# A change to a kernel

A Trainium2 kernel in raw Bass. Each change is traced through the code before it is run; then its result is given, and at the end why.

## The inputs

From the reference program:

~~~python
D_MODEL = 1024
BATCH = 1
SEQ = 1024
DEPTH = 1
GRID_W = 64
CTX_LEN = 256
HY_WIDTH = 512
HY_ORDER = 2
HY_COLS = (HY_ORDER + 1) * HY_WIDTH
S5_WIDTH = 512
S5_GROUP = 16
S5_GROUPS = S5_WIDTH // S5_GROUP
S5_STATE = 64
MIX_WIDTH = HY_WIDTH + S5_WIDTH
IN_COLS = HY_COLS + S5_WIDTH
SHORT_CONV = 3
POS_EMB_DIM = 33
FILTER_WIDTH = 64
FILTER_OUT = HY_ORDER * 2 * HY_WIDTH
DECAY_FAST = 0.3
DECAY_SLOW = 1.5
DECAY_TARGET = 1e-2
N_EXPERTS = 16
EXPERT_FF = 2816
CAPACITY_FACTOR = 2
N_MOD = 6
NORM_EPS = 1e-6
kernel_name = "hybrid_hyena_s5_ec_dit_block"
~~~

The reference program's inputs, by name, type and shape:

~~~text
x: float32 [1, 1024, 1024]
c: float32 [1, 1024]
ctx: float32 [1, 256, 1024]
c_ctx: float32 [1024]
mod_w: float32 [1, 1024, 6144]
mod_b: float32 [1, 6144]
norm1_g: float32 [1, 1024]
norm2_g: float32 [1, 1024]
w_in: float32 [1, 1024, 2048]
w_out: float32 [1, 1024, 1024]
conv_w: float32 [1, 3, 1536]
conv_b: float32 [1, 1536]
hy_w1: float32 [1, 33, 64]
hy_b1: float32 [1, 64]
hy_freq: float32 [1, 2, 64]
hy_w2: float32 [1, 64, 64]
hy_b2: float32 [1, 64]
hy_w3: float32 [1, 64, 2048]
hy_b3: float32 [1, 2048]
hy_bias: float32 [1, 2, 512]
s5_lam_re: float32 [1, 2, 32, 64]
s5_lam_im: float32 [1, 2, 32, 64]
s5_log_step: float32 [1, 2, 32]
s5_b_re: float32 [1, 2, 32, 64, 16]
s5_b_im: float32 [1, 2, 32, 64, 16]
s5_c_re: float32 [1, 2, 32, 16, 64]
s5_c_im: float32 [1, 2, 32, 16, 64]
s5_d: float32 [1, 512]
s5_glu_w: float32 [1, 512, 512]
s5_glu_b: float32 [1, 512]
router_w: float32 [1, 1024, 16]
ex_w_gate: float32 [1, 16, 1024, 2816]
ex_w_up: float32 [1, 16, 1024, 2816]
ex_w_down: float32 [1, 16, 2816, 1024]
final_g: float32 [1024]
~~~

## The kernel

This version passes the check below. Parts that the changes do not touch are left out, as marked.

~~~python
import math
from contextlib import ExitStack
import concourse.bass as bass
import numpy as np
from concourse import mybir
F32 = mybir.dt.float32
F32R = mybir.dt.float32r
I32 = mybir.dt.int32
U32 = mybir.dt.uint32
ALU = mybir.AluOpType
ACT = mybir.ActivationFunctionType
AX = mybir.AxisListType
P = 128
D = 1024
SEQ = 1024
CTX = 256
TOK = CTX + SEQ
# ... lines 18 to 27 left out
XCH = SEQ // T
EPS = 1e-6
NE, FF, CAP = 16, 2816, 128
HALF = SEQ // 2
FEATS, FW = 33, 64
ROUND = 12582912.0
TURN = 6.2831845
INV_TURN = 1.0 / (2.0 * math.pi)
NEXP = 2 * (T + 1)
LAGS = (2 * T - 1) * NH
ROWS = {"c": (0, 8), "c_ctx": (8, 8), "norm1": (16, 8), "conv": (24, 36), "conv_b": (60, 12),
# ... lines 39 to 45 stand in the diff
        return m.reshape(4, P, -1).transpose(1, 0, 2)
    def blocks(mats):
        a = np.stack([tiles(m) for m in mats], 1)
# ... lines 49 to 61 stand in the diff
    fr = np.linspace(1e-4, bands - 1, bands)
    out["feats_t"] = np.concatenate([tt[None], np.cos(np.outer(fr, omega)), -np.sin(np.outer(fr, omega))]).astype(np.float32)
    deltas = np.abs(np.linspace(math.log(1e-2) / 0.3, math.log(1e-2) / 1.5, HY))
    out["decay"] = np.ascontiguousarray(np.exp(-np.outer(tt, deltas)).reshape(8, P, HY).transpose(1, 0, 2)).astype(np.float32)
    steps = np.concatenate([np.arange(T + 1), np.arange(T, -1, -1), np.arange(CH)])
    out["steps"] = np.tile(steps.astype(np.float32), (P, 1))
    out["identity"] = np.eye(P, dtype=np.float32)
# ... lines 69 to 78 left out
class Core:
    def __init__(self, nc, ctx, ins, consts, out):
# ... lines 81 to 83 left out
        self.ps = ctx.enter_context(nc.psum_tensor("psum", [P, 8, 512], F32))
        a = self.arena
        kb = 256
        def at(first, n, start=0):
            return a[:, int((start + first) * kb):int((start + first) * kb) + int(n * kb)]
        self.at = at
# ... lines 90 to 93 left out
        self.spec = at(88, 32).rearrange("p (a f c) -> p a f c", a=4, f=4)
        self.ring = at(120, 32).rearrange("p (s n) -> p s n", s=4)
# ... lines 96 to 118 left out
        self.spec_d = dram("scratch_spec", 2, 4, P, 2048)
        self.mod_d = dram("scratch_mod", 4, D)
        self.x1_d, self.x2_d = dram("scratch_x1", P, 8, HY), dram("scratch_x2", P, HQ, SEQ)
        self.z_u = nc.dram_tensor("scratch_u", (S5W, T, CH), F32).ap()
        self.z_y = nc.dram_tensor("scratch_y", (S5W, T, XCH), F32).ap()
        self.h2 = nc.dram_tensor("scratch_h2", (SEQ, D), F32).ap()
        self.moe = nc.dram_tensor("scratch_moe", (SEQ, D), F32).ap()
        self.stage_sems = []
    def over(self, name, first, n, dtype=F32R):
        return self.nc.alloc_sbuf_tensor_at(name, [P, n * 256], dtype, offset=self.base + first * 1024)[:, :]
# ... lines 129 to 136 left out
def prepare(k):
    nc, ps = k.nc, k.ps
    NC = 2 * PAIRS
    QA = 4
    NU, NSLOT = 24, 3
# ... lines 142 to 148 stand in the diff
    half = k.at(64, 4).rearrange("p (w c) -> p w c", w=2)
    fb = k.at(68, 8).rearrange("p (b w c) -> p b w c", b=2, w=2)
    ab = [k.at(at, 4).rearrange("p (w c) -> p w c", w=2) for at in (76, 140)]
    hid2 = k.at(80, 4)
    w3 = k.at(84, 8)
# ... lines 154 to 185 left out
    used, ev, tr, rowput, kload, kmm, kf, absd, summed, asum, accd, amm, afree, sdr, own, pown, hybin = (
        k.sem("a_" + n) for n in ("used", "ev", "tr", "rowput", "kload", "kmm", "kf", "abs", "summed", "asum", "acc", "amm", "afree", "sd", "own", "pown", "hyb"))
    aready, adone, cn, otd, epd, bdd, str_, lmm, sev, put_in, put_out, put_lw = (
        k.sem("s_" + n) for n in ("aready", "adone", "cneg", "ot", "ep", "bd", "tr", "lmm", "ev", "put_in", "put_out", "put_lw"))
    dmm, cp, done = (k.sem("d_" + n) for n in ("mm", "cp", "done"))
    wgot = [k.sem(f"a_w{s}") for s in range(NSLOT)]
    biasin = [k.sem(f"a_bias{s}") for s in range(2)]
    dgot = [k.sem(f"d_got{s}") for s in range(2)]
    sput = [k.sem(f"d_put{s}") for s in range(2)]
    row_banks = (6, 0)
    def table(eng, link, out, q, d, cre, cim, first, sign, s0, s1):
# ... lines 197 to 199 left out
        pr, pi = bcast(pre[:, cols, e], shape), bcast(pim[:, cols, e], shape)
# ... lines 201 to 204 left out
        eng.tensor_tensor(o[1], cr, pi, ALU.mult)
        eng.tensor_tensor(m0, ci, pi, ALU.mult)
        link(eng.tensor_tensor(m1, ci, pr, ALU.mult))
        eng.tensor_tensor(o[0], o[0], m0, ALU.subtract)
# ... lines 209 to 211 left out
    with nc.Block() as block:
        @block.sync
        def _(sp):
# ... lines 215 to 217 left out
            def unit(u):
                c4, kk = divmod(u, 8)
                if u >= NSLOT:
                    sp.wait_ge(used, u - NSLOT + 1)
                sp.dma_start(wbuf[:, u % NSLOT], wmod[:, kk, c4 * 2 * D:(c4 + 1) * 2 * D]).then_inc(wgot[u % NSLOT], 16)
# ... lines 223 to 227 left out
                for g in range(4):
                    n = c4 * 2 * D + g * 512
                    sp.dma_start(mod_rows[32 * g:32 * g + 1, c4 % 2, :], k.i["mod_b"][0:1, n:n + 512]).then_inc(biasin[c4 % 2], 16)
            def row_out(c4):
                sp.wait_ge(ev, c4 + 1)
# ... lines 233 to 245 stand in the diff
            rows_of("c", k.i["c"].rearrange("b (k p) -> (b k) p", p=P))
            rows_of("c_ctx", k.i["c_ctx"].rearrange("(k p) -> k p", p=P))
            rows_of("norm1", k.i["norm1_g"].rearrange("b (k p) -> (b k) p", p=P))
            rows_of("conv", k.i["conv_w"].rearrange("l w (k p) -> (l w k) p", p=P))
# ... lines 250 to 258 left out
            unit(0)
# ... lines 260 to 266 left out
            unit(1)
            unit(2)
            for u in range(3, 7):
                unit(u)
            dft(0)
            dft(1)
            bias(1)
            for u in range(7, 11):
                unit(u)
            hyb(0)
# ... lines 277 to 300 stand in the diff
        @block.gpsimd
        def _(pool):
            nc.gpsimd.memset(k.ones, 1.0).then_inc(ready, 1)
            pool.wait_ge(ready, 1)
# ... lines 305 to 329 left out
        def _(pe):
            def unit(u):
                c4, kk = divmod(u, 8)
                pe.wait_ge(wgot[u % NSLOT], 16 * (u // NSLOT + 1))
                if kk == 0 and c4:
                    pe.wait_ge(ev, c4)
                for g in range(4):
                    last = nc.tensor.matmul(ps[32 * g:32 * g + 32, 4, :], silu_c[:, kk, :], wbuf[:, u % NSLOT, g * 512:(g + 1) * 512], start=kk == 0, stop=kk == KD - 1)
                last.then_inc(used, 1)
# ... lines 339 to 346 left out
            def row_sums(order, j):
                pe.wait_ge(absd, 8 * order + j + 1)
                if order and j == 0:
                    pe.wait_ge(accd, 1)
                for w in range(2):
                    g = 2 * (j % 2) + w
                    last = nc.tensor.matmul(ps[32 * g:32 * g + 32, 5, :], k.ones[:, 0:32], ab[j % 2][:, w, :], start=j < 2, stop=j >= 6)
                last.then_inc(summed, 1)
            def column_sums(order):
                pe.wait_ge(accd, order + 1)
                pe.wait_ge(kf, 8 * order + 8)
                last = nc.tensor.matmul(ps[:, 6, :], sel, acc, start=True, stop=True)
                if order:
# ... lines 360 to 383 stand in the diff
                for i in range(4):
                    r, d = divmod(i, 2)
                    if i >= 2 or q:
                        pe.wait_ge(sev, 5 * q + max(i - 1, 0))
                    for a in range(QA):
                        last = nc.tensor.transpose(ps[:, 6 + i % 2, a * P:(a + 1) * P], ep[:, r, d, a, :], k.ident)
                    last.then_inc(str_, 1)
                pe.wait_ge(otd, q + 1)
                pe.wait_ge(bdd, q + 1)
                pe.wait_ge(sev, 5 * q + 3)
                o = [ps[32 * a:32 * a + 32, 6, 0:LAGS] for a in range(QA)]
                lhs = lambda r, d, a: bd[:, r, d * QA + a].rearrange("p w h -> p (w h)")
                for r in range(2):
                    for a in range(QA):
                        nc.tensor.matmul(o[a][:, 0:112], lhs(r, 1, a), ot[:, r, 1, a, NH:P], start=r == 0, stop=r == 1)
                for i, (r, d) in enumerate(((0, 0), (1, 0), (0, 1), (1, 1))):
                    for a in range(QA):
                        c = (ct[:, 0], cneg)[r]
                        nc.tensor.matmul(o[a][:, 112:128], lhs(r, d, a), c[:, d * PAIRS + QA * q + a, :], start=i == 0, stop=i == 3)
                for r in range(2):
                    for a in range(QA):
                        last = nc.tensor.matmul(o[a][:, 128:240], lhs(r, 0, a), ot[:, r, 0, a, 0:112], start=r == 0, stop=r == 1)
                last.then_inc(lmm, 1)
# ... lines 407 to 414 left out
            unit(0)
# ... lines 416 to 430 left out
            unit(1)
            pe.wait_ge(sine, 2)
            pe.wait_ge(kload, 48)
            for j in range(8):
# ... lines 435 to 437 left out
                if j:
                    row_sums(0, j - 1)
                unit(2 + j)
            pe.wait_ge(brawd, 1)
            pe.wait_ge(ev, 1)
            for b in range(4):
                last = nc.tensor.transpose(ps[:, 3, b * P:(b + 1) * P], mod_rows[:, 0, b * P:(b + 1) * P], k.ident)
# ... lines 445 to 464 stand in the diff
                if j:
                    row_sums(1, j - 1)
# ... lines 467 to 481 stand in the diff
            act.dma_start(feats, k.c["feats_t"]).then_inc(hload, 16)
            for i, src in enumerate((k.i["hy_b1"], k.i["hy_b2"], k.i["hy_freq"][0, 0:1], k.i["hy_freq"][0, 1:2])):
                act.dma_start(vec[:, i:i + 1], src.rearrange("l n -> n l")).then_inc(hload, 16)
            act.dma_start(w2, k.i["hy_w2"][0]).then_inc(hload, 16)
# ... lines 486 to 491 left out
            def absolute(order, j):
                n = 8 * order + j
                act.wait_ge(kf, n + 1)
                if n >= 2:
                    act.wait_ge(summed, n - 1)
                nc.scalar.activation(ab[j % 2], fb[:, j % 2], ACT.Abs).then_inc(absd, 1)
# ... lines 498 to 509 stand in the diff
                    act.wait_ge(str_, 4 * q + i + 1)
                    if q and i == 0:
                        act.wait_ge(put_in, 16 * q)
                    nc.scalar.activation(et[:, r, d], ps[:, 6 + i % 2, :].rearrange("p (a n) -> p a n", a=QA), ACT.Copy).then_inc(sev, 1)
                act.wait_ge(sev, 5 * q + 4)
                act.dma_start(k.s5_in[q], et.rearrange("p r d a n -> p (r d a n)")).then_inc(put_in, 16)
                act.wait_ge(lmm, q + 1)
                if q:
                    act.wait_ge(put_lw, 16 * q)
                nc.scalar.activation(lw, ps[:, 6, 0:LAGS], ACT.Copy).then_inc(sev, 1)
                act.wait_ge(sev, 5 * q + 5)
                act.dma_start(k.s5_local[QA * q:QA * q + QA].rearrange("a w n -> (a w) n"), lw).then_inc(put_lw, 16)
# ... lines 522 to 524 left out
            nc.scalar.activation(k.at(178.5, 4), ps[:, 2:4, :].rearrange("p b n -> p (b n)"), ACT.Copy).then_inc(brawd, 1)
            act.wait_ge(aready, 1)
            nc.scalar.activation(dt, lt[:, 64:96], ACT.Exp).then_inc(adone, 1)
            for j in range(8):
# ... lines 529 to 531 left out
                    nc.scalar.activation(sc[0], sc[0], ACT.Exp).then_inc(adone, 1)
                if j == 4:
                    act.wait_ge(aready, 3)
                    nc.scalar.activation(sc[1], sc[1], ACT.Sin, scale=TURN)
                    nc.scalar.activation(sc[2], sc[2], ACT.Sin, scale=TURN).then_inc(adone, 1)
# ... lines 537 to 556 stand in the diff
        def _(dve):
            link = Links(dve, own)
            def hidden(layer):
                dve.wait_ge(hmm, layer + 1)
                z = ps[0:FW, 6:8, :].rearrange("p b n -> p (b n)")
                link(ts(hid0, z, vec[:, layer:layer + 1], vec[:, 4 + layer:5 + layer], ALU.add, ALU.mult))
                link(ts(hid1, hid0, ROUND, ROUND, ALU.add, ALU.subtract))
                tt(hid1, hid0, hid1, ALU.subtract).then_inc(hready, 1)
            def kernel_rows(order, j):
# ... lines 566 to 575 left out
                tt(sd[:, 0, j, :], fw, bw, ALU.add)
                tt(sd[:, 1, j, :], bw, fw, ALU.subtract).then_inc(kf, 1)
            def add_bias_tap(order):
# ... lines 579 to 583 left out
                tt(sd[0:1, 0, 0, :], sd[0:1, 0, 0, :], t, ALU.add).then_inc(sdr, 1)
                if order == 0:
                    nc.vector.reciprocal(k.inv_row, ps[:, 6, :]).then_inc(afree, 1)
                else:
                    nc.vector.reciprocal(k.inv_col, ps[:, 7, 0:HQ]).then_inc(afree, 1)
            def mod_row(c4):
                dve.wait_ge(used, 8 * c4 + 8)
# ... lines 591 to 607 stand in the diff
                table(nc.vector, link, ep, q, d, bbar[:, 0], bbar[:, 1], (T + 2, 0), 1, t3, t4)
                if d:
                    nc.vector.tensor_copy(t3[:, 0:1], t4[:, 0:1]).then_inc(epd, 1)
            def diagonals(q):
                if q:
# ... lines 613 to 630 left out
            def steps1():
                for s in (sc[1], sc[2]):
                    link(ts(pre, s, ROUND, ROUND, ALU.add, ALU.subtract))
                    link(tt(s, s, pre, ALU.subtract))
                ts(w0, tau, float(T), None, ALU.mult).then_inc(aready, 1)
                dve.wait_ge(aready, 3)
                link(ts(w1s, w0, ROUND, ROUND, ALU.add, ALU.subtract))
                tt(k.tau8, w0, w1s, ALU.subtract)
# ... lines 639 to 644 left out
            def factors():
# ... lines 646 to 653 left out
                link(tt(q1, q1, w1s, ALU.subtract))
# ... lines 655 to 660 left out
            def scaled_inputs():
# ... lines 662 to 667 left out
                tt(bbar[:, 0], bbar[:, 0], sb[0], ALU.subtract)
# ... lines 669 to 700 left out
                kernel_rows(0, j)
                if j == 1:
                    dve.wait_ge(ctd, 1)
                if j in extras:
                    extras[j]()
# ... lines 706 to 745 stand in the diff
    NQ, A = 8, 2
    C, G = 2 * A, 2 * A
    chunks = [12, 13, 14, 15, 4, 5, 6, 7, 8, 9, 10, 11, 0, 1, 2, 3]
    NCT = len(chunks)
    units = [(n, s) for s in (2, 0, 1) for n in range(3)] + [(3, s) for s in (2, 0, 1)] + [(n, s) for n in range(4, NCT) for s in range(2)]
# ... lines 751 to 764 left out
    x_high, x_low = (k.over(f"p_x{n}", 48 + 32 * i, 32).rearrange("p (k t) -> p k t", k=KD) for i, n in enumerate(("high", "low")))
    c_high, c_low = (k.over(f"p_c{n}", 112 + 8 * i, 8).rearrange("p (k t) -> p k t", k=KD) for i, n in enumerate(("high", "low")))
# ... lines 767 to 802 left out
    with nc.Block() as block:
        @block.sync
        def _(sp):
# ... lines 806 to 891 left out
            sp.dma_start(k.ring[:, 0, :], k.c["dft_signal"][0].rearrange("p m k n -> p (m k n)")).then_inc(pre, 16)
# ... lines 893 to 899 left out
        def _(pe):
# ... lines 901 to 907 left out
            def product(i):
# ... lines 909 to 915 left out
                high, low = (c_high, c_low) if s == 2 else (x_high, x_low)
                for kk in range(KD):
                    nc.tensor.matmul(o, whigh[n % NW][:, kk], high[:, kk, t], start=kk == 0, stop=False)
                    nc.tensor.matmul(o, whigh[n % NW][:, kk], low[:, kk, t], start=False, stop=False)
# ... lines 920 to 930 left out
            def states(q):
# ... lines 932 to 937 left out
                for c in range(C):
                    d, a = divmod(c, A)
# ... lines 940 to 991 left out
        def _(act):
# ... lines 993 to 1001 left out
            def scaled(n):
# ... lines 1003 to 1005 left out
                nc.scalar.activation(xn[:, n % 2, :], xin[:, n % NX, :], ACT.Copy, scale=k.rstd[:, n:n + 1]).then_inc(norm, 1)
            def high_tile(n):
                act.wait_ge(ev, n + 1)
                high = c_high if n < 2 else x_high
                nc.scalar.activation(high[:, :, columns_of(n)], h[:, n % 2], ACT.Copy).then_inc(hhi, 1)
            def high_part(n):
# ... lines 1012 to 1014 left out
                nc.scalar.activation(whigh[n % NW], wraw[n % NW], ACT.Copy).then_inc(whi, 1)
            def middle(i):
# ... lines 1017 to 1024 left out
                elif 11 <= n < 15:
                    act.wait_ge(x2o[n - 11], 16)
                elif n == 15:
# ... lines 1028 to 1030 left out
            def keep(m):
# ... lines 1032 to 1036 left out
                nc.scalar.activation(k.v[:, 4 * r:4 * r + 4, q * P:(q + 1) * P], ps[:, turn_bank(m), :].rearrange("p (j c) -> p j c", j=4), ACT.Copy).then_inc(vev, 1)
            def sines(q):
                cos, sin = cs[q % 4]
                act.wait_ge(angs, q + 1)
                nc.scalar.activation(sin, sin, ACT.Sin, scale=TURN).then_inc(sins, 1)
                act.wait_ge(angc, q + 1)
                nc.scalar.activation(cos, cos, ACT.Sin, scale=TURN).then_inc(sins, 1)
            def states(q):
# ... lines 1045 to 1049 left out
                for c in range(C):
                    act.wait_ge(smm, q * C + c + 1)
                    nc.scalar.activation(bre[:, c, :], ps[:, 4 + c % 2, 0:CH], ACT.Copy)
                    nc.scalar.activation(bim[:, c, :], ps[:, 4 + c % 2, CH:2 * CH], ACT.Copy).then_inc(sev, 1)
            def outputs(q):
# ... lines 1055 to 1057 left out
                nc.scalar.activation(ys[q % 2].rearrange("p (a w) j -> p w a j", w=2), ps[:, 6:8, 0:A * P].rearrange("p w (a j) -> p w a j", a=A), ACT.Copy).then_inc(oev, 1)
# ... lines 1059 to 1091 left out
            sines(0)
            for i in range(7, len(units)):
# ... lines 1094 to 1097 left out
                if i == 8:
                    sines(1)
                if i == 9:
                    sines(2)
                if i >= 11 and i - 11 in range(0, 15, 3):
                    sines(3 + (i - 11) // 3)
# ... lines 1104 to 1111 left out
        def _(pool):
            for n in range(NT):
                high, low = (c_high, c_low) if n < 2 else (x_high, x_low)
                t = columns_of(n)
                pool.wait_ge(hhi, n + 1)
                nc.gpsimd.tensor_tensor(low[:, :, t], h[:, n % 2], high[:, :, t].bitcast(F32), ALU.subtract).then_inc(hlo, 1)
        flat = lambda x: x.rearrange("p c j -> p (c j)")
        @block.vector
        def _(dve):
# ... lines 1121 to 1138 left out
            def low_part(n):
                dve.wait_ge(whi, n + 1)
                tt(wlow[n % NW], wraw[n % NW], whigh[n % NW].bitcast(F32), ALU.subtract).then_inc(wlo, 1)
# ... lines 1142 to 1159 left out
            def keep(m):
                q, r = divmod(m, 2)
# ... lines 1162 to 1166 left out
            def unit(i):
                if i < 12:
                    inputs(i)
                else:
                    neighbours(i)
                if i - 1 in ends and ends[i - 1] + NW < NCT:
                    low_part(ends[i - 1] + NW)
                for m in turns.get(i, []):
                    if m < 8:
                        keep(m)
            def angles(q):
                cos, sin = cs[q % 4]
                if q == 3:
                    dve.wait_ge(uout[2], 16)
                for d in range(2):
                    cols = slice(d * PAIRS + A * q, d * PAIRS + A * q + A)
                    link(tt(sin[:, A * d:A * d + A, :], bcast(k.tau8[:, cols], [P, A, CH]), k.steps[:, NEXP:NEXP + CH].unsqueeze(1).to_broadcast([P, A, CH]), ALU.mult))
                link(ts(turn_t, sin, ROUND, ROUND, ALU.add, ALU.subtract))
                link(tt(sin, sin, turn_t, ALU.subtract))
                ts(cos, sin, 0.25, None, ALU.add).then_inc(angs, 1)
                dve.wait_ge(angs, q + 1)
                link(ts(turn_t, cos, ROUND, ROUND, ALU.add, ALU.subtract))
                tt(cos, cos, turn_t, ALU.subtract).then_inc(angc, 1)
# ... lines 1190 to 1195 left out
            def turn_in(q):
                cos, sin = cs[q % 4]
# ... lines 1198 to 1204 left out
                tt(t1, bre, cos, ALU.mult)
                tt(t3, bim, sin, ALU.mult)
                tt(t2, bim, cos, ALU.mult)
                link(tt(t4, bre, sin, ALU.mult))
                tt(t1, t1, t3, ALU.add)
                link(tt(t2, t2, t4, ALU.subtract))
# ... lines 1211 to 1215 left out
            def turn_back(q):
                cos, sin = cs[q % 4]
                (bre, bim), (t1, t2) = bu[q % 2], t12[q % 2]
                tt(t1, bre, cos, ALU.mult)
                tt(t3, bim, sin, ALU.mult)
                tt(t2, bre, sin, ALU.mult)
                link(tt(t4, bim, cos, ALU.mult))
                tt(t1, t1, t3, ALU.subtract)
# ... lines 1224 to 1237 left out
            unit(0)
            unit(1)
            evacuate(4)
            unit(2)
# ... lines 1242 to 1244 left out
            unit(3)
# ... lines 1246 to 1249 left out
            unit(4)
# ... lines 1251 to 1253 left out
            unit(5)
            unit(6)
            unit(7)
            angles(1)
            unit(8)
            factors(0)
            angles(2)
            for q in range(NQ):
                i = 8 + 3 * q
                turn_in(q)
                unit(i + 1)
                scans(q)
                turn_back(q)
                unit(i + 2)
# ... lines 1268 to 1271 left out
                unit(i + 3)
            for i in range(33, len(units)):
                unit(i)
def long_convs(k):
    nc, ps = k.nc, k.ps
    g = k.at(48, 32).rearrange("p (a f c) -> p a f c", a=4, f=4)
    half = k.at(152, 8).rearrange("p (b w c) -> p b w c", b=2, w=2)
# ... lines 1279 to 1281 left out
    ring = [k.sem(f"l_ring{s}") for s in range(4)]
    sgot = [k.sem(f"l_spec{f}") for f in range(4)]
    mm, cp, own, done, inv, fin = (k.sem("l_" + n) for n in ("mm", "cp", "own", "done", "inv", "fin"))
# ... lines 1285 to 1287 left out
    with nc.Block() as block:
        @block.sync
        def _(sp):
            def signal(f):
                sp.dma_start(k.ring[:, f, :], k.c["dft_signal"][f].rearrange("p m k n -> p (m k n)")).then_inc(ring[f], 16)
            def inverse(i):
                sp.dma_start(k.ring[:, i, :], k.c["dft_inverse"][i].rearrange("p k n -> p (k n)")).then_inc(ring[i], 16)
            def spectra(order, f):
                sp.dma_start(k.spec[:, :, f, :], k.spec_d[order, f].rearrange("p (a c) -> p a c", a=4)).then_inc(sgot[f], 16)
# ... lines 1297 to 1302 left out
            for i in range(4):
                sp.wait_ge(mm, i + 1)
                inverse(i)
                if i:
                    sp.wait_ge(done, i)
                    spectra(1, i - 1)
            sp.wait_ge(done, 4)
# ... lines 1310 to 1324 left out
            sp.wait_ge(done, 8)
# ... lines 1326 to 1330 left out
        def _(pe):
            def forward(order, f, mats):
                m = k.ring[:, f, :].rearrange("p (m k n) -> p m k n", m=4, k=4)
                for mat in mats:
                    for kk in range(4):
                        last = nc.tensor.matmul(ps[:, bank(order, f) + mat, :], m[:, mat, kk, :], k.v[:, 4 * (mat % 2) + kk, :], start=kk == 0, stop=kk == 3)
                return last
            def backward(order, n, kks):
                par, tile = divmod(n, 4)
                for cs in range(2):
                    m = k.ring[:, 2 * par + cs, :].rearrange("p (k n) -> p k n", k=4)
# ... lines 1342 to 1346 left out
            for order in range(2):
                loads = 16 * (2 * order)
                for f in range(4):
                    if order or f:
                        pe.wait_ge(ring[f], loads + 16 if f or not order else 32)
                    if f >= 2:
                        pe.wait_ge(done, 4 * order + f - 1)
# ... lines 1354 to 1360 left out
                pe.wait_ge(done, 4 * order + 3)
                pe.wait_ge(ring[0], loads + 16)
                pe.wait_ge(ring[1], loads + 32)
                for n in range(4):
                    backward(order, n, (0, 1, 2))
                pe.wait_ge(done, 4 * order + 4)
                for n in range(4):
                    par, tile = divmod(n, 4)
                    for cs in range(2):
                        m = k.ring[:, cs, :].rearrange("p (k n) -> p k n", k=4)
# ... lines 1371 to 1374 left out
                pe.wait_ge(ring[2], loads + 32)
                pe.wait_ge(ring[3], loads + 32)
# ... lines 1377 to 1380 left out
        def _(act):
            for order in range(2):
                for f in range(4):
                    i = 4 * order + f
                    act.wait_ge(mm, i + 1)
                    if i >= 2:
                        act.wait_ge(done, i - 1)
                    b = bank(order, f)
                    nc.scalar.activation(half[:, f % 2, 0, :], ps[:, b + 1, :], ACT.Copy)
                    nc.scalar.activation(half[:, f % 2, 1, :], ps[:, b + 3, :], ACT.Copy).then_inc(cp, 1)
# ... lines 1391 to 1395 left out
            for kk in (3, 0, 1):
                nc.scalar.activation(k.w_high[kk], k.wo[:, kk, :], ACT.Copy).then_inc(whi, 1)
            for q in range(4):
                act.wait_ge(fin, 13 + q)
                nc.scalar.activation(k.x_high[q], k.x2t[:, q, :], ACT.Copy).then_inc(xhi, 1)
        @block.vector
        def _(dve):
            link = Links(dve, own)
            tt = nc.vector.tensor_tensor
            def combine(order, f):
                i = 4 * order + f
                dve.wait_ge(cp, i + 1)
                dve.wait_ge(sgot[f], 16 * order + 16)
                b = bank(order, f)
                co, so = half[:, f % 2, 0, :], half[:, f % 2, 1, :]
                re, um, reb, umb = (u[:, i, :] for i in range(4))
                tt(re, ps[:, b, :], co, ALU.add)
                tt(umb, ps[:, b, :], co, ALU.subtract)
                tt(um, ps[:, b + 2, :], so, ALU.add)
                link(tt(reb, ps[:, b + 2, :], so, ALU.subtract))
                for bar, (a, m) in enumerate(((re, um), (reb, umb))):
                    kre, kim = k.spec[:, 2 * bar, f, :], k.spec[:, 2 * bar + 1, f, :]
                    t0, t1, t2, t3 = (u[:, 4 + i, :] for i in range(4))
                    tt(t0, a, kre, ALU.mult)
                    tt(t1, m, kim, ALU.mult)
                    tt(t2, m, kre, ALU.mult)
                    link(tt(t3, a, kim, ALU.mult))
                    tt(a, t0, t1, ALU.add)
                    link(tt(m, t2, t3, ALU.subtract))
                if order == 1 and f == 0:
                    dve.wait_ge(inv, 8)
                tt(g[:, 0, f, :], re, umb, ALU.add)
                tt(g[:, 1, f, :], um, reb, ALU.add)
                tt(g[:, 2, f, :], re, umb, ALU.subtract)
                tt(g[:, 3, f, :], um, reb, ALU.subtract).then_inc(done, 1)
                dve.wait_ge(done, i + 1)
            def gated(n):
                par, tile = divmod(n, 4)
# ... lines 1434 to 1436 left out
            def low_weights(i, kk):
                dve.wait_ge(whi, i + 1)
                tt(k.w_low[kk], k.wo[:, kk, :], k.w_high[kk].bitcast(F32), ALU.subtract).then_inc(wlo, 1)
            def low_rows(q):
                dve.wait_ge(xhi, q + 1)
                tt(k.x_low[q], k.x2t[:, q, :], k.x_high[q].bitcast(F32), ALU.subtract).then_inc(xlo, 1)
            for f in range(4):
                combine(0, f)
# ... lines 1445 to 1448 left out
            for f in range(4):
                combine(1, f)
# ... lines 1451 to 1468 left out
def output_and_route(k):
    nc, ps = k.nc, k.ps
# ... lines 1471 to 1476 left out
    y_high, y_low = ([k.over(f"g_y{n}{q}", at + 4 * q, 4) for q in range(4)] for n, at in (("high", 16), ("low", 56)))
# ... lines 1478 to 1494 left out
    with nc.Block() as block:
# ... lines 1496 to 1516 left out
        def _(act):
            nc.scalar.activation(w_high[2], wo[:, 2, :], ACT.Copy).then_inc(whi, 1)
            r = ROWS["glu_b"][0]
            for n in range(8):
                q, h = divmod(n, 2)
# ... lines 1522 to 1525 left out
            for q in range(4):
                act.wait_ge(fin, 2 * q + 2)
                nc.scalar.activation(y_high[q], y5[:, q, :], ACT.Copy).then_inc(yhi, 1)
                nc.scalar.activation(w_high[4 + q], wo[:, 4 + q, :], ACT.Copy).then_inc(whi, 1)
            def squares(n):
                m, h = divmod(n, 2)
# ... lines 1532 to 1540 left out
            def turned(m):
# ... lines 1542 to 1544 left out
                nc.scalar.activation(h2t, ps[:, 0:2, :].rearrange("p b n -> p (b n)"), ACT.Copy).then_inc(tev, 1)
# ... lines 1546 to 1555 left out
        def _(pool):
            for i, kk in enumerate((2, 4, 5, 6, 7)):
                pool.wait_ge(whi, i + 1)
                nc.gpsimd.tensor_tensor(w_low[kk], wo[:, kk, :], w_high[kk].bitcast(F32), ALU.subtract).then_inc(wlo, 1)
        @block.tensor
        def _(pe):
            def products(n, tiles):
                m, h = divmod(n, 2)
# ... lines 1564 to 1585 left out
            for n in range(8):
                q, h = divmod(n, 2)
# ... lines 1588 to 1618 left out
        def _(dve):
            link = Links(dve, own)
            for n in range(8):
                q, h = divmod(n, 2)
# ... lines 1623 to 1626 left out
            for q in range(4):
                dve.wait_ge(yhi, q + 1)
                nc.vector.tensor_tensor(y_low[q], y5[:, q, :], y_high[q].bitcast(F32), ALU.subtract).then_inc(ylo, 1)
            dve.wait_ge(xg, 32)
            def residual(n):
                m, h = divmod(n, 2)
# ... lines 1633 to 1666 left out
            nc.vector.tensor_tensor(lg, z, bcast(mx, [P, 8, NE]), ALU.subtract).then_inc(ex, 1)
# ... lines 1668 to 1685 left out
            nc.vector.tensor_scalar(ib, both[:, 3, 1], float(HALF), None, ALU.add)
# ... lines 1687 to 1690 left out
            link(nc.vector.tensor_tensor(ia, ia, ib, ALU.subtract))
# ... lines 1692 to 1694 left out
class Weights:
# ... lines 1696 to 1699 left out
    NS, NHI = 6, 3
# ... lines 1701 to 1723 left out
def experts(k):
    nc, ps = k.nc, k.ps
# ... lines 1726 to 1729 left out
    low = [k.over(f"w_low{s}", 16 * s, 16) for s in range(NS)]
# ... lines 1731 to 1742 left out
    used, hi_done, lo_done, idxr, gat, xtr, xev, silu, amul, atr, ahi, alo, yev, put, spared = (
        k.sem("e_" + n) for n in ("used", "high", "low", "idx", "gather", "xtr", "xev", "silu", "amul", "atr", "ahi", "alo", "yev", "put", "spared"))
# ... lines 1745 to 1753 left out
    with nc.Block() as block:
# ... lines 1755 to 1791 left out
        def _(pe):
# ... lines 1793 to 1807 left out
            def products(e, last_e):
                pe.wait_ge(xev, e + 1)
                for n in range(UNITS):
                    pe.wait_ge(lo_done, e * UNITS + n + 1)
                    h, l = high[n % NHI], low[n % NS]
# ... lines 1813 to 1826 left out
                    else:
# ... lines 1828 to 1831 left out
                        for i in range(tiles[d]):
                            f = 4 * d + i
                            a = slice(f * P, (f + 1) * P)
                            for x, m, first in ((at_h, h, True), (at_h, l, False), (at_l, h, False)):
                                for half in range(2):
                                    last = nc.tensor.matmul(ps[:, 6 + half, :], x[:, a], m[:, i * D + half * 512:i * D + (half + 1) * 512],
# ... lines 1838 to 1848 left out
        def _(act):
            def high_part(e, n):
# ... lines 1851 to 1853 left out
                nc.scalar.activation(high[n % NHI][:, 0:w], raw[n % NS][:, 0:w], ACT.Copy).then_inc(hi_done, 1)
            def high_tokens(e):
                act.wait_ge(xtr, e + 1)
                nc.scalar.activation(xt_h, ps[:, 4:6, :].rearrange("p b n -> p (b n)"), ACT.Copy).then_inc(xhi, 1)
            def step(e, last_e):
                for n in range(UNITS):
                    if n + 2 < UNITS:
                        high_part(e, n + 2)
                    elif not last_e:
                        high_part(e + 1, n + 2 - UNITS)
                    if n % 4 == 2 and n < DOWN:
                        c, w = n // 4, chunks[n // 4][1]
                        act.wait_ge(used, multiplied(e, n - 1))
                        if c:
                            act.wait_ge(amul, e * NCW + c)
                        nc.scalar.activation(sg[:, 0:w], two(0, w), ACT.Silu).then_inc(silu, 1)
                    if n % 4 == 1 and 5 <= n <= DOWN + 1:
                        c = n // 4 - 1
                        act.wait_ge(atr, e * NCW + c + 1)
                        nc.scalar.activation(at_h[:, at_cols(c)], two(4, chunks[c][1]), ACT.Copy).then_inc(ahi, 1)
                    if n == XT_AT + 1 and not last_e:
                        high_tokens(e + 1)
# ... lines 1876 to 1878 left out
            experts_of(act, step)
        @block.vector
        def _(dve):
            def low_part(e, n):
                dve.wait_ge(hi_done, e * UNITS + n + 1)
                w = elements(n)
                nc.vector.tensor_tensor(low[n % NS][:, 0:w], raw[n % NS][:, 0:w], high[n % NHI][:, 0:w].bitcast(F32), ALU.subtract).then_inc(lo_done, 1)
            def low_tokens(e):
                dve.wait_ge(xhi, e + 1)
                nc.vector.tensor_tensor(xt_l, ps[:, 4:6, :].rearrange("p b n -> p (b n)"), xt_f, ALU.subtract).then_inc(xev, 1)
            def step(e, last_e):
                for n in range(UNITS):
                    if n + 1 < UNITS:
                        low_part(e, n + 1)
                    elif not last_e:
                        low_part(e + 1, 0)
                    if n and n % 4 == 0 and n <= DOWN:
                        c, w = n // 4 - 1, chunks[n // 4 - 1][1]
                        dve.wait_ge(silu, e * NCW + c + 1)
                        dve.wait_ge(used, multiplied(e, n - 1))
                        if c:
                            dve.wait_ge(atr, e * NCW + c)
                        nc.vector.tensor_tensor(act_[:, 0:w], sg[:, 0:w], two(2, w), ALU.mult).then_inc(amul, 1)
                    if n % 4 == 1 and 5 <= n <= DOWN + 1:
                        c = n // 4 - 1
                        dve.wait_ge(ahi, e * NCW + c + 1)
                        nc.vector.tensor_tensor(at_l[:, at_cols(c)], two(4, chunks[c][1]), at_f[:, at_cols(c)], ALU.subtract).then_inc(alo, 1)
                    if n == XT_AT + 1 and not last_e:
                        low_tokens(e + 1)
                dve.wait_ge(used, multiplied(e, UNITS - 1))
                dve.wait_ge(idxr, 2 * e + 1)
                nc.vector.scalar_tensor_tensor(ye, ps[:, 6:8, :].rearrange("p b n -> p (b n)"), k.gate_t[:, which(e)], k.bc[:, k.G2, :], ALU.mult, ALU.mult).then_inc(yev, 1)
# ... lines 1911 to 1913 left out
            experts_of(dve, step)
# ... lines 1915 to 1950 left out
def build(nc, ins, consts, out, until=99):
    with ExitStack() as ctx:
# ... lines 1953 to 1957 left out
        k.x_high, k.x_low = ([k.over(f"g_x{n}{q}", at + 4 * q, 4) for q in range(4)] for n, at in (("high", 112), ("low", 32)))
# ... lines 1959 to 1969 left out
def kernel(**inputs):
# ... lines 1971 to 1976 left out
    for name in _INS:
        a = _np.ascontiguousarray(inputs[name])
        arrays[f"in_{name}"] = a
        ins[name] = nc.dram_tensor(f"in_{name}", a.shape, _mybir.dt.from_np(a.dtype), kind="ExternalInput").ap()
    for name, a in shape_constants().items():
        arrays[f"const_{name}"] = a
        consts[name] = nc.dram_tensor(f"const_{name}", a.shape, _mybir.dt.from_np(a.dtype), kind="ExternalInput").ap()
    out = nc.dram_tensor("out", (1, SEQ, D), _mybir.dt.float32, kind="ExternalOutput").ap()
# ... lines 1985 to 1987 left out
~~~

## The check

Each version is built for the chip and then run in the instruction-level simulator with its race detector on. The run must end, and the outputs must be finite and agree with the reference within bounds. A version can fail by a data race, a semaphore race, a deadlock, NaN or inf, wrong values, a read of memory that it has not written, or a refusal by the build. The simulator fills memory that was never written with NaN and refuses most reads of bytes that still belong to an earlier tile. The race detector takes semaphore waits and drains, with what follows from them, as order. Queue order serves between TensorE's matmuls and transposes, except in the row-tile case below; on another engine it does not order a compute instruction's write after an earlier compute instruction's read, whatever the distance. It also counts as data races, when nothing orders them, two engines on one PSUM bank and 32-partition quadrant, reads included; two matmuls from different row tiles of one tiling mode into one bank and quadrant; and two Pool instructions in which different Q7 cores both read or both write the same 16 partitions, the cores being counted from each operand's start partition. A wait on an engine's compute instruction covers its earlier compute instructions. Most reads of SBUF or PSUM bytes last written under another tensor's name are refused, padding included.

## Change 1, to the kernel above

~~~diff
--- before.py
+++ after.py
@@ -39,7 +39,8 @@
         "d": (72, 4), "glu_b": (76, 4), "mod_b": (80, 16)}
 NROWS = 96
 def shape_constants():
-    f = np.arange(HALF, dtype=np.float64)
+    low = np.arange(HALF // 2, dtype=np.float64)
+    f = np.concatenate([low, HALF - 1 - low])
     tp = np.arange(HALF, dtype=np.float64)
     out = {}
     def tiles(m):
@@ -49,13 +50,16 @@
         return np.ascontiguousarray(a.reshape(P, 4, 4, 4, P).transpose(3, 0, 1, 2, 4)).astype(np.float32)
     def ang(shift):
         return [2 * np.pi * np.outer(2 * tp + par + shift, f + 0.5) / (2 * SEQ) for par in range(2)]
-    even, odd = ang(0.0)
-    out["dft_filter"] = blocks([np.cos(even), np.cos(odd), np.sin(even), np.sin(odd)])
+    quarter = [2 * np.pi * np.outer(4 * low + r, low + 0.5) / (2 * SEQ) for r in range(4)]
+    cos, sin = ([fn(a) for a in quarter] for fn in (np.cos, np.sin))
+    mats = np.stack([sin[0], sin[2], sin[1], sin[3], cos[1], -cos[3], cos[0], cos[2], cos[1], cos[3], sin[1], -sin[3]])
+    mats = mats.reshape(2, 6, 2, P, 2, P).transpose(4, 0, 3, 1, 2, 5)
+    out["dft_filter"] = np.ascontiguousarray(mats.reshape(4, P, 6, 2, P)).astype(np.float32)
     even, odd = ang(0.5)
     out["dft_signal"] = blocks([np.cos(even), np.cos(odd), np.sin(even), np.sin(odd)])
     inv = [fn(a).T / SEQ for a in (even, odd) for fn in (np.cos, np.sin)]
     out["dft_inverse"] = np.ascontiguousarray(np.stack([tiles(m) for m in inv])).astype(np.float32)
-    t = np.concatenate([np.arange(0, SEQ, 2), np.arange(1, SEQ, 2)])
+    t = np.concatenate([np.arange(r, SEQ, 4) for r in range(4)])
     tt = np.linspace(0.0, 1.0, SEQ, dtype=np.float32)[t].astype(np.float64)
     bands = (FEATS - 1) // 2
     omega = 2.0 * np.pi * t / SEQ
@@ -142,7 +146,8 @@
     tt, ts, stt = nc.vector.tensor_tensor, nc.vector.tensor_scalar, nc.vector.scalar_tensor_tensor
     sd = k.greg.rearrange("p (w j c) -> p w j c", w=2, j=8)
     ring = k.at(32, 16).rearrange("p (s n) -> p s n", s=2)
-    spec = k.at(48, 16).rearrange("p (s a c) -> p s a c", s=2, a=4)
+    spec = [k.at(48, 16).rearrange("p (s a c) -> p s a c", s=2, a=4)] * 3 + [k.at(84, 16).rearrange("p (s a c) -> p s a c", s=2, a=4)]
+    even_p, even_m = ([k.at(at, 2) for at in ats] for ats in ((72, 76), (74, 78)))
     raw = k.at(48, 8)
     hid0, hid1 = (k.at(56 + 4 * i, 4)[0:FW, :] for i in range(2))
     feats = k.at(64, 4)[0:FEATS, :]
@@ -233,13 +238,15 @@
                 for g in range(4):
                     r, h = divmod(4 * (c4 - 1) + g, 2)
                     sp.dma_start(k.mod_d[r:r + 1, h * 512:h * 512 + 512], mod_rows[32 * g:32 * g + 1, c4 % 2, :]).then_inc(rowput, 16)
-            def dft(g):
-                if g >= 2:
-                    sp.wait_ge(dmm, 2 * (g - 2) + 2)
-                sp.dma_start(ring[:, g % 2, :], k.c["dft_filter"][g % 4].rearrange("p m k n -> p (m k n)")).then_inc(dgot[g % 2], 16)
-            def spec_out(g):
-                sp.wait_ge(done, 2 * g + 2)
-                sp.dma_start(k.spec_d[g // 4, g % 4], spec[:, g % 2].rearrange("p a c -> p (a c)")).then_inc(sput[g % 2], 16)
+            def dft(h):
+                if h >= 2:
+                    sp.wait_ge(dmm, 3 * (h - 2) + 3)
+                sp.dma_start(ring[:, h % 2, 0:1536], k.c["dft_filter"][h % 4].rearrange("p m k n -> p (m k n)")).then_inc(dgot[h % 2], 16)
+            def spec_out(i):
+                order, g = divmod(i, 2)
+                sp.wait_ge(done, 6 * i + 6)
+                for s in (1, 0):
+                    sp.dma_start(k.spec_d[order, 2 * s + g], spec[i][:, s].rearrange("p a c -> p (a c)")).then_inc(sput[s], 16)
             def hyb(order):
                 sp.wait_ge(absd, 8 * order + 7)
                 sp.dma_start(fb[0:1, 0, 0, :], k.i["hy_bias"][0, order:order + 1, :]).then_inc(hybin, 16)
@@ -277,24 +284,29 @@
             unit(11)
             unit(12)
             bias(2)
-            for g in range(4):
-                unit(13 + 2 * g)
-                if g < 2:
-                    dft(g + 2)
-                spec_out(g)
-                if g < 3:
-                    unit(14 + 2 * g)
+            unit(13)
+            dft(2)
+            unit(14)
+            unit(15)
+            dft(3)
+            unit(16)
+            spec_out(0)
+            unit(17)
+            unit(18)
             row_out(1)
             dft(4)
+            unit(19)
+            unit(20)
             dft(5)
-            for u in range(20, NU):
+            spec_out(1)
+            for u in range(21, NU):
                 unit(u)
             hyb(1)
             row_out(2)
-            for g in range(4, 8):
-                if g + 2 < 8:
-                    dft(g + 2)
-                spec_out(g)
+            dft(6)
+            dft(7)
+            spec_out(2)
+            spec_out(3)
             for s in range(2):
                 sp.wait_ge(sput[s], 64)
             sp.wait_ge(rowput, 128)
@@ -360,24 +372,20 @@
                     for q in range(HQ):
                         last = nc.tensor.matmul(ps[:, 7, q:q + 1], acc[:, q * P:(q + 1) * P], sel[:, 0:1], start=True, stop=True)
                 last.then_inc(amm, 1)
-            def matrix(g, mat):
-                m = ring[:, g % 2, :].rearrange("p (m k n) -> p m k n", m=4, k=4)
-                for kk in range(4):
-                    last = nc.tensor.matmul(ps[:, mat, :], m[:, mat, kk, :], sd[:, mat // 2, 4 * (mat % 2) + kk, :], start=kk == 0, stop=kk == 3)
-                return last
-            def sines(g, between=None):
-                pe.wait_ge(dgot[g % 2], 16 * (g // 2 + 1))
-                if g:
-                    pe.wait_ge(done, 2 * g - 1)
-                matrix(g, 2)
-                if between:
-                    between()
-                matrix(g, 3).then_inc(dmm, 1)
-            def cosines(g):
-                if g:
-                    pe.wait_ge(done, 2 * g)
-                matrix(g, 0)
-                matrix(g, 1).then_inc(dmm, 1)
+            def step(i):
+                h, s = i // 3, i % 6
+                pe.wait_ge(dgot[h % 2], 16 * (h // 2 + 1))
+                if i >= 3:
+                    pe.wait_ge(done, i - 2)
+                m = ring[:, h % 2, 0:1536].rearrange("p (m k n) -> p m k n", m=6, k=2)
+                seq = sd[:, 0 if s >= 3 else 1]
+                for b in range(2):
+                    r = 2 * b + (1 if s % 3 else 0)
+                    o = ps[:, 1 + s % 3 if s % 3 else b, :]
+                    for kk in range(2):
+                        last = nc.tensor.matmul(o, m[:, 2 * (s % 3) + b, kk, :], seq[:, 2 * r + kk, :],
+                                                start=kk == 0 and (b == 0 or s % 3 == 0), stop=kk == 1 and (b == 1 or s % 3 == 0))
+                last.then_inc(dmm, 1)
             def quarter(q):
                 pe.wait_ge(afree, q // 2 + 1)
                 pe.wait_ge(epd, q + 1)
@@ -445,20 +453,22 @@
             last.then_inc(tr, 1)
             pe.wait_ge(kf, 8)
             pe.wait_ge(colsd, 3)
-            sines(0, lambda: row_sums(0, 7))
+            step(0)
+            row_sums(0, 7)
+            unit(10)
+            step(1)
             column_sums(0)
-            unit(10)
+            unit(11)
+            step(2)
             pe.wait_ge(sdr, 1)
-            cosines(0)
-            unit(11)
-            for g in range(1, 4):
-                sines(g)
-                unit(10 + 2 * g)
-                cosines(g)
-                unit(11 + 2 * g)
-                if g % 2:
-                    quarter(g // 2)
-            pe.wait_ge(done, 8)
+            units_at = {3: 12, 4: 13, 6: 14, 7: 15, 9: 16, 10: 17}
+            for i in range(3, 12):
+                step(i)
+                if i in units_at:
+                    unit(units_at[i])
+                if i % 6 == 5:
+                    quarter(i // 6)
+            pe.wait_ge(done, 12)
             pe.wait_ge(sev, 10)
             for j in range(8):
                 kernel_rows(1, j)
@@ -467,15 +477,18 @@
                 if j < 6:
                     unit(18 + j)
             pe.wait_ge(kf, 16)
-            sines(4, lambda: row_sums(1, 7))
+            step(12)
+            row_sums(1, 7)
+            step(13)
             column_sums(1)
+            step(14)
             pe.wait_ge(sdr, 2)
-            cosines(4)
-            for g in range(5, 8):
-                sines(g)
-                cosines(g)
-                if g % 2:
-                    quarter(g // 2)
+            step(15)
+            step(16)
+            quarter(2)
+            for i in range(17, 24):
+                step(i)
+            quarter(3)
         @block.scalar
         def _(act):
             act.dma_start(w1, k.i["hy_w1"][0]).then_inc(hload, 16)
@@ -498,12 +511,11 @@
             def total(order):
                 act.wait_ge(summed, 8 * order + 8)
                 nc.scalar.activation(acc, ps[:, 5, :], ACT.Copy).then_inc(accd, 1)
-            def half_of(g, pos):
-                i, pair = 2 * g + pos, 1 - pos
+            def half_of(i):
                 act.wait_ge(dmm, i + 1)
-                if i >= 2:
-                    act.wait_ge(done, i - 1)
-                nc.scalar.activation(half[:, pair, :], ps[:, 2 * pair + 1, :], ACT.Copy).then_inc(cp, 1)
+                if i >= 6:
+                    act.wait_ge(done, i - 5)
+                nc.scalar.activation(half[:, (i // 3) % 2, :], ps[:, 1, :], ACT.Copy).then_inc(cp, 1)
             def quarter(q):
                 for i in range(4):
                     r, d = divmod(i, 2)
@@ -537,20 +549,22 @@
                 if j == 6:
                     act.wait_ge(used, 8)
                     nc.scalar.activation(mod_rows[:, 0, :], ps[:, 4, :], ACT.Copy).then_inc(ev, 1)
+            half_of(0)
             total(0)
-            for g in range(4):
-                half_of(g, 0)
-                half_of(g, 1)
-                if g % 2:
-                    quarter(g // 2)
+            half_of(3)
+            quarter(0)
+            half_of(6)
+            half_of(9)
+            quarter(1)
             for j in range(8):
                 absolute(1, j)
+            half_of(12)
             total(1)
-            for g in range(4, 8):
-                half_of(g, 0)
-                half_of(g, 1)
-                if g % 2:
-                    quarter(g // 2)
+            half_of(15)
+            quarter(2)
+            half_of(18)
+            half_of(21)
+            quarter(3)
             act.wait_ge(put_in, 64)
             act.wait_ge(put_lw, 64)
         @block.vector
@@ -591,17 +605,33 @@
                 dve.wait_ge(biasin[c4 % 2], 64)
                 r = mod_rows[:, c4 % 2, :]
                 tt(r, ps[:, 4, :], r, ALU.add).then_inc(ev, 1)
-            def combine(g, pos):
-                i, pair = 2 * g + pos, 1 - pos
-                dve.wait_ge(cp, i + 1)
-                if g >= 2:
-                    dve.wait_ge(sput[g % 2], 16 * (g // 2))
-                o, h, b = spec[:, g % 2], half[:, pair, :], ps[:, 2 * pair, :]
-                tt(o[:, pair, :], b, h, ALU.add)
-                if pair == 0:
-                    tt(o[:, 2, :], b, h, ALU.subtract).then_inc(done, 1)
+            def even(i):
+                h = i // 3
+                dve.wait_ge(cp, h + 1)
+                if h % 2:
+                    dve.wait_ge(summed, 8 * (i // 12) + 7)
+                tt(even_p[h % 2], ps[:, 0, :], half[:, h % 2, :], ALU.add)
+                tt(even_m[h % 2], ps[:, 0, :], half[:, h % 2, :], ALU.subtract).then_inc(done, 1)
+                dve.wait_ge(done, i + 1)
+            def odd(i):
+                group, s = i // 6, i % 6
+                dve.wait_ge(dmm, i + 1)
+                o, b = spec[group][:, (s + 2) % 3], ps[:, 1 + s % 3, :]
+                if group in (1, 2) and s < 3:
+                    dve.wait_ge(sput[s - 1], 16 * group)
+                if s == 1:
+                    tt(o[:, 1, :], b, even_p[0], ALU.add)
+                    tt(o[:, 3, :], b, even_p[0], ALU.subtract).then_inc(done, 1)
+                elif s == 2:
+                    tt(o[:, 1, :], b, even_m[0], ALU.subtract)
+                    tt(o[:, 3, :], b, even_m[0], ALU.add).then_inc(done, 1)
+                elif s == 4:
+                    tt(o[:, 0, :], even_p[1], b, ALU.add)
+                    tt(o[:, 2, :], even_p[1], b, ALU.subtract).then_inc(done, 1)
                 else:
-                    tt(o[:, 3, :], h, b, ALU.subtract).then_inc(done, 1)
+                    tt(o[:, 0, :], even_m[1], b, ALU.add)
+                    tt(o[:, 2, :], even_m[1], b, ALU.subtract).then_inc(done, 1)
+                dve.wait_ge(done, i + 1)
             def states_table(q, d):
                 if q:
                     dve.wait_ge(str_, 4 * q)
@@ -706,40 +736,48 @@
             modulation_columns()
             factors()
             scaled_inputs()
+            even(0)
             add_bias_tap(0)
-            combine(0, 0)
+            odd(1)
+            odd(2)
             states_table(0, 0)
+            even(3)
             states_table(0, 1)
-            combine(0, 1)
             diagonals(0)
-            combine(1, 0)
-            combine(1, 1)
+            odd(4)
+            odd(5)
+            even(6)
             states_table(1, 0)
-            combine(2, 0)
+            odd(7)
+            odd(8)
+            even(9)
             states_table(1, 1)
-            combine(2, 1)
+            odd(10)
             mod_row(1)
             diagonals(1)
-            combine(3, 0)
-            combine(3, 1)
+            odd(11)
             for j in range(8):
                 kernel_rows(1, j)
             mod_row(2)
             states_table(2, 0)
+            even(12)
             add_bias_tap(1)
-            combine(4, 0)
+            odd(13)
+            odd(14)
             states_table(2, 1)
-            combine(4, 1)
             diagonals(2)
-            combine(5, 0)
-            combine(5, 1)
+            even(15)
+            odd(16)
+            odd(17)
             states_table(3, 0)
-            combine(6, 0)
+            even(18)
+            odd(19)
+            odd(20)
             states_table(3, 1)
-            combine(6, 1)
+            even(21)
+            odd(22)
             diagonals(3)
-            combine(7, 0)
-            combine(7, 1)
+            odd(23)
 def mix(k):
     nc, ps = k.nc, k.ps
     NT, NX, NW, NZ = TOK // P, 5, 3, 3
~~~

### Trace

1. The diff, in order.
- `shape_constants`: reorders the frequencies `f`. `dft_filter` becomes six pairs of quarter matrices, and `t` is split by residue mod 4.
- `prepare` buffers: `spec` becomes a list, three times 48..64 and once 84..100. `even_p` is at 72 and 76, `even_m` at 74 and 78.
- Sync: `dft(h)` waits on `dmm` in threes, `spec_out(i)` on `done` in sixes with `sput[0]` and `sput[1]`. The order of unit, dft and spec_out calls changes.
- Tensor: `step(i)` replaces `sines`/`cosines`, on banks 0..3, with one `dmm` each. Units 10..17 are interleaved differently.
- Scalar: `half_of(i)` now runs only for i = 0, 3, 6, ..., with `cp` once per three steps.
- Vector: `even(i)` and `odd(i)` replace `combine`, with one `done` each. The places of `states_table`, `mod_row` and `diagonals` change.

2. Constant shapes. Twelve 256 by 256 matrices reshape to (2, 6, 2, P, 2, P). The transpose gives (2, 2, P, 6, 2, P), then (4, P, 6, 2, P). Per partition that is 6*2*128 = 1536 elements, which matches `ring[:, h % 2, 0:1536]`. Index h = 2*group + set, and `step` takes h = i // 3 (mod 4 at the load). This agrees.

3. PSUM banks. For s % 3 == 0 the outputs are banks 0 and 1; for 1, bank 2; for 2, bank 3. Step 0 has no `done` wait. Could it hit the row products in banks 0 and 1 (`row_banks = (6, 0)`)? `pe.wait_ge(kf, 8)` precedes it, and `kf` 8 comes from the last instruction of the vector engine's `kernel_rows(0, 7)`. Bank 3 held the column transposes, and `pe.wait_ge(colsd, 3)` stands before step 0. Step 3 rewrites banks 0 and 1 after `done` >= 1, that is after `even(0)`, which itself waited for `cp` 1, so both readers have finished. Step 4 waits `done` >= 2 (`odd(1)`, bank 2), and step 5 waits `done` >= 3 (`odd(2)`, bank 3). Closed.

4. Accumulation. For banks 2 and 3, four matmuls form one group: start on b = 0, kk = 0, and stop on b = 1, kk = 1. For banks 0 and 1 each b has its own start and stop. The Trainium skill's PSUM page says a start clears its whole bank; no second group is open in the same bank here.

5. `even_p[0]`/`even_m[0]` at 72..76 lie on `fb[:, 1]`. Does `even(0)` overwrite what `absolute(0, 7)` reads? `even(0)` waits `cp` 1 from `half_of(0)`, placed after the scalar loop that holds the order-0 `absolute` calls, and a wait on an engine's compute instruction covers its earlier compute instructions. `even_p[1]`/`even_m[1]` at 76..80 lie on `ab[0]`, last read by `row_sums(0, 6)`. That raises `summed` to 7, and `even(3)` waits for 7. In order 1, `even(15)` waits 8*1+7 = 15, which is `row_sums(1, 6)`. `hyb(0)` writes `fb[0:1, 0, 0, :]`, at 68..70, apart from these. Closed.

6. `half` slots. `half_of(6)` reuses slot 0, last read by `even(0)`, and waits `done` >= 1. `half_of(9)` reuses slot 1 and waits `done` >= 4, which is `even(3)`. `done` counts in step order, because the vector list runs 0, 1, 2, 3, 4, ... without exchange. Closed.

7. `sd` and the bias tap. Steps 0..2 read `sd[:, 1]`; `add_bias_tap` writes `sd[0:1, 0, 0, :]`, read by step 3 after `sdr` 1. The vector engine reaches the tap after `even(0)`, which needs only step 0. The tensor engine then runs `row_sums(0, 7)`, unit 10, step 1, `column_sums(0)`. The scalar engine does `half_of(0)` then `total(0)`, so `accd` 1 arrives. No cycle.

8. Sync queue for order 0. unit(13) waits `used` 11, dft(2) waits `dmm` 3, unit(14) waits 12, and unit(15) waits 13 (unit 12, issued after step 3). dft(3) waits `dmm` 6, and unit(16) waits `used` 14 (unit 13, after step 4). spec_out(0) waits `done` 6. Step 6 needs dft(2) and step 9 needs dft(3). `odd(7)` waits `sput[0]` 16 and `odd(8)` waits `sput[1]` 16, both from spec_out(0). All can be met.

9. Now the modulation units against the vector order. Tensor trips from `units_at = {3: 12, 4: 13, 6: 14, 7: 15, 9: 16, 10: 17}`:
- i = 6: step 6 (`done` >= 4), unit 14.
- i = 7: step 7 (`done` >= 5), unit 15, bringing `used` to 16.
- i = 8: step 8 (`done` >= 6).
- i = 9: step 9 (`done` >= 7, from `even(6)`), `dmm` becomes 10. Then unit(16).

Unit(16) has c4, kk = divmod(16, 8) = (2, 0), so `if kk == 0 and c4: pe.wait_ge(ev, c4)` waits for `ev` >= 2. Who gives the second `ev`? The first is the scalar copy at j == 6. The second is `tt(r, ps[:, 4, :], r, ALU.add).then_inc(ev, 1)` in `mod_row(1)`.

10. Where does `mod_row(1)` stand? The vector list reads `even(9)`, `states_table(1, 1)`, `odd(10)`, `mod_row(1)`. `odd(10)` begins with `dve.wait_ge(dmm, i + 1)`, so `dmm` >= 11. Each `step` adds one, so 11 is the completion of step 10. Step 10 is issued in trip i = 10, behind unit(16) on the same tensor queue. The cycle: unit(16) waits for `mod_row(1)`, which stands behind `odd(10)`, which waits for step 10, which stands behind unit(16).

11. Could another `ev` break it? `row_out(c4)` waits `ev` >= c4 + 1, so `ev` 2 is meant to be row 1, and the printed later vector calls are `mod_row(2)` only after order 1's rows. Was the old order free of it? There unit(16) came after `sines(3)`, and `mod_row(1)` followed `combine(2, 1)`, before `combine(3, 0)`. It needed `cosines(2)` and unit(15), which preceded unit(16). The change put one vector item too many ahead of `mod_row(1)`.

12. Does anything stop earlier than this? Quarter 0: `diagonals(0)` precedes `odd(4)`, and `quarter(0)` on the tensor engine follows step 5, which needs only `done` 3. The scalar `quarter(0)` follows `half_of(3)`, and `half_of(6)` follows it. `even(9)` needs `cp` 4, that is `half_of(9)`, with `dmm` 10 and `done` 4, both met. So the engines reach trip 9 and stop there.

13. Later places, briefly. `spec[3]` at 84..100 covers `w3` (84..92), last needed by `kernel_rows(1, j)`, which step 12's `kf` 16 wait follows. What stands at 92..100 is in left-out lines. Order 1 has no unit among its steps, so no like cycle forms.

14. Weighing. No race or bad read shows in the printed lines before the stop. The cycle of steps 9 and 10 rests on fixed queue orders and counts, so it holds on every schedule. The forecast is a deadlock in `prepare`, with the tensor engine at unit(16) on `ev` >= 2 and the vector engine in `odd(10)` on `dmm` >= 11.

Verdict before the run: it deadlocks (chance of passing: 3 in 100).

### Result

The version deadlocked.

~~~text
DeadlockException: Deadlock detected!
simulate(): machine quiescent with 35 timeline(s) still parked — deadlock:
  core 0 I-1069: parked on SemWait { wait: SyncWait { sync_type: semaphore, id: 146, ant_name: Some("s_tr"), wait_mode: sem_ge_imm, wait_value: Some(5), wait_reg: None }, receive_overhead_ns: 4 }
  core 0 I-1405: parked on SemWait { wait: SyncWait { sync_type: semaphore, id: 152, ant_name: Some("d_mm"), wait_mode: sem_ge_imm, wait_value: Some(11), wait_reg: None }, receive_overhead_ns: 7 }
  core 0 I-159: parked on SemWait { wait: SyncWait { sync_type: semaphore, id: 124, ant_name: Some("a_ev"), wait_mode: sem_ge_imm, wait_value: Some(2), wait_reg: None }, receive_overhead_ns: 0 }
  core 0 I-270: parked on SemWait { wait: SyncWait { sync_type: semaphore, id: 147, ant_name: Some("s_lmm"), wait_mode: sem_ge_imm, wait_value: Some(2), wait_reg: None }, receive_overhead_ns: 35 }
[cut]
~~~

## Trying a fix

Steps 9 and 10 of the trace already found this fault. The printed waits match: `a_ev` for 2 is unit(16) on the tensor engine, `d_mm` for 11 is `odd(10)` on the vector engine, and `s_tr` 5 and `s_lmm` 2 are the scalar `quarter(1)` behind them. The message is cut.

~~~diff
--- before.py
+++ after.py
@@ -753,6 +753,6 @@
             even(9)
             states_table(1, 1)
+            mod_row(1)
             odd(10)
-            mod_row(1)
             diagonals(1)
             odd(11)
~~~

`mod_row(1)` needs `used` 16, from unit 15 behind step 7, so `ev` 2 now comes without step 10. Unit(16), step 10 and `odd(10)` then follow, and `diagonals(1)` still precedes tensor `quarter(1)`. Sync meets its later waits in order. `done` keeps its order, since `mod_row` does not raise it. The risk is a second fault hidden until now, likeliest in what stands at 92 to 100 when `spec[3]` is written. Chance of passing: 80 in 100.

The patched version passed the check.

The pass confirms that raising `ev` to 2 ahead of `odd(10)` cures the stop; it gives up none of the change and adds no wait. The patched version was not run on a chip. Two readings were too firm: sync's `row_out(1)` also waits for `ev` 2, so that line need not be unit 16. "`s_tr` 5 and `s_lmm` 2 are the scalar `quarter(1)`" cannot hold for both: that queue takes `str_` first, so the other is likely in a left-out line.

## Why change 1 failed

The deciding rule comes from the code: each queue runs in program order, and each holds a wait that only work behind the other's wait can satisfy. Before the change `mod_row(1)` followed `combine(2, 1)`, which needed only products issued ahead of unit 16. The Trainium skill's page on debugging hangs names unsatisfiable semaphore waits as a cause, so a chip would hang too (not run).

The trace in hindsight. The forecast was right, and steps 9 and 10 decided it. Step 11's account of the old order recounts correctly: `combine(2, 1)` needed `dmm` 6, from `cosines(2)`, issued before unit 16.

Steps 3 and 5 rest partly on left-out lines: the raising of `colsd` and the order-0 `absolute` calls. Step 13 left the contents of 92 to 100 open; the patched version keeps `spec[3]` there, so its pass settles that doubt for the simulator. No second fault showed.

To carry over. When work is split into finer steps and reordered on several queues, take each wait that needs another engine's result (here `ev` 2 at unit 16), find the call that gives it, and check that everything queued before that call can finish without any work behind the wait.
